# A change to a kernel

A Trainium2 kernel in raw Bass. Each change is traced through the code before it is run; then its result is given, and at the end why.

## The inputs

From the reference program:

~~~python
D_MODEL = 1024
BATCH = 1
SEQ = 256
DEPTH = 2
D_FF = 2816
A_HEADS = 8
A_KV_HEADS = 2
A_HEAD_DIM = 64
WINDOW = 128
A_BLOCK = 128
B_HEADS = 4
B_KEY_DIM = 128
B_VAL_DIM = 128
B_CHUNK = 64
C_HEADS = 16
C_Q_RANK = 256
C_KV_RANK = 256
C_NOPE = 64
C_ROPE = 32
C_V = 64
C_QBLOCK = 128
ROPE_THETA = 10000.0
LN_EPS = 1e-5
RMS_EPS = 1e-6
DEEPNORM_ALPHA = (2 * DEPTH) ** 0.25
DEEPNORM_BETA = (8 * DEPTH) ** -0.25
N_EVEN = (DEPTH + 1) // 2
N_ODD = DEPTH // 2
N_SUB = 3
A_Q_W = A_HEADS * A_HEAD_DIM
A_KV_W = A_KV_HEADS * A_HEAD_DIM
B_K_W = B_HEADS * B_KEY_DIM
B_V_W = B_HEADS * B_VAL_DIM
HYB_SPLITS = (A_Q_W, A_KV_W, A_KV_W, B_K_W, B_K_W, B_K_W, B_V_W, B_V_W)
HYB_IN = sum(HYB_SPLITS)
HYB_OUT = A_Q_W + B_V_W
MLA_DOWN = C_Q_RANK + C_KV_RANK + C_ROPE
F32 = jnp.float32
kernel_name = 'hybrid_swa_hgrn2_mla_macaron_deepnorm_adaln'
_drawn_inputs = setup_inputs
def setup_inputs(seed: int = 0) -> dict:
    key = jax.random.key(seed)
    ks = jax.random.split(key, 24)
    nrm = lambda k, shape, s: jax.random.normal(k, shape, F32) * s
    d = D_MODEL
    return {
        'x': nrm(ks[0], (BATCH, SEQ, d), 1.0),
        'c': nrm(ks[1], (BATCH, d), 1.0),
        'positions': jnp.broadcast_to(jnp.arange(SEQ, dtype=jnp.int32), (BATCH, SEQ)),
        'ada_w': nrm(ks[2], (DEPTH, d, N_SUB * 3 * d), 0.1 * d ** -0.5),
        'ada_b': nrm(ks[3], (DEPTH, N_SUB * 3 * d), 0.01),
        'ln_g': 1.0 + nrm(ks[4], (DEPTH, N_SUB, d), 0.01),
        'ln_b': nrm(ks[5], (DEPTH, N_SUB, d), 0.01),
        'ffn_w_gate': nrm(ks[6], (DEPTH, 2, d, D_FF), d ** -0.5),
        'ffn_w_up': nrm(ks[7], (DEPTH, 2, d, D_FF), d ** -0.5),
        'ffn_w_down': nrm(ks[8], (DEPTH, 2, D_FF, d), DEEPNORM_BETA * D_FF ** -0.5),
        'hyb_w_in': nrm(ks[9], (N_EVEN, d, HYB_IN), d ** -0.5),
        'hyb_w_out': nrm(ks[10], (N_EVEN, HYB_OUT, d), DEEPNORM_BETA * HYB_OUT ** -0.5),
        'attn_sink': nrm(ks[11], (N_EVEN, A_HEADS), 0.5),
        'hgrn_lb_logits': nrm(ks[12], (DEPTH + 1, B_K_W), 0.1),
        'hgrn_norm_w': 1.0 + nrm(ks[13], (N_EVEN, B_HEADS, B_VAL_DIM), 0.01),
        'mla_w_down': nrm(ks[14], (N_ODD, d, MLA_DOWN), d ** -0.5),
        'mla_q_norm': 1.0 + nrm(ks[15], (N_ODD, C_Q_RANK), 0.01),
        'mla_kv_norm': 1.0 + nrm(ks[16], (N_ODD, C_KV_RANK), 0.01),
        'mla_w_uq': nrm(ks[17], (N_ODD, C_Q_RANK, C_HEADS * (C_NOPE + C_ROPE)), C_Q_RANK ** -0.5),
        'mla_w_ukv': nrm(ks[18], (N_ODD, C_KV_RANK, C_HEADS * (C_NOPE + C_V)), C_KV_RANK ** -0.5),
        'mla_w_out': nrm(ks[19], (N_ODD, C_HEADS * C_V, d), DEEPNORM_BETA * (C_HEADS * C_V) ** -0.5),
    }
def setup_inputs(seed=0):
    import zlib
    import numpy as np
    out = dict(_drawn_inputs(seed))
    spreads = {}
    factors = {'ada_b': 6.899,
     'attn_sink': 8.0,
     'hgrn_lb_logits': 8.0,
     'hgrn_norm_w': 8.0,
     'mla_q_norm': 8.0,
     'mla_kv_norm': 8.0}
    for name, (base, spread) in spreads.items():
        noise = np.random.default_rng([zlib.crc32(name.encode()), seed]).standard_normal(out[name].shape)
        drawn = base * np.exp(spread * noise) if base else spread * noise
        out[name] = jnp.asarray(drawn.astype(out[name].dtype))
    for name, factor in factors.items():
        out[name] = (out[name] * factor).astype(out[name].dtype)
    return out
~~~

## The kernel

This version passes the check below. Parts that the changes do not touch are left out, as marked.

~~~python
import math
from contextlib import ExitStack
import numpy as np
import concourse.bass as bass
from concourse import mybir
F32 = mybir.dt.float32
F32R = mybir.dt.float32r
I32 = mybir.dt.int32
ALU = mybir.AluOpType
ACT = mybir.ActivationFunctionType
AX = mybir.AxisListType
P = 128
D = 1024
SEQ = 256
DFF = 2816
KD = D // P
NT = SEQ // P
# ... lines 18 to 25 left out
RING = 6
RAW = 3
SLOT = 2048
# ... lines 29 to 31 left out
def build(nc, A, out):
# ... lines 33 to 40 left out
    with ExitStack() as ctx:
        def sb(name, shape, dt=F32):
            return ctx.enter_context(nc.sbuf_tensor(name, shape, dt))
        def sem(name):
            return ctx.enter_context(nc.semaphore(name))
        w_raw = sb("w_raw", [P, RAW, SLOT])
        w_hi = sb("w_hi", [P, RING, SLOT], F32R)
        w_lo = sb("w_lo", [P, RING, SLOT], F32R)
        x = sb("x", [P, NT, D])
        hT_hi = sb("hT_hi", [P, KD, SEQ], F32R)
        hT_lo = sb("hT_lo", [P, KD, SEQ], F32R)
        gate_row = sb("gate_row", [P, D])
        spare_row = sb("spare_row", [P, D])
        c_row = sb("c_row", [P, D])
# ... lines 55 to 73 left out
        ada_raw = [arena[:, n:n + D] for n in (0, 1024, 2048, 4096, 5120, 6144)]
# ... lines 75 to 122 left out
        m_o = sb("m_o", [P, NT, D])
# ... lines 124 to 136 left out
        gate_dram = nc.dram_tensor("gate_scratch", (6, D), F32, kind="Internal").ap()
# ... lines 138 to 141 left out
        raw_full = [sem(f"raw_full{i}") for i in range(RAW)]
        hi_ready = sem("hi_ready")
        lo_ready = [sem(f"lo_ready{i}") for i in range(RING)]
        slot_free = [sem(f"slot_free{i}") for i in range(RING)]
        ada_full = [sem(f"ada_full{i}") for i in range(ADA_RING)]
        piece_done = sem("piece_done")
        consts_in = sem("consts_in")
        cond_in = sem("cond_in")
        cond_spread = sem("cond_spread")
# ... lines 151 to 156 stand in the diff
        head_f = sem("head_f")
        head_hi = sem("head_hi")
        head_h = sem("head_h")
        head_full = [sem(f"head_full{a}") for a in range(HEAD)]
# ... lines 161 to 166 stand in the diff
        mods_ready = sem("mods_ready")
        gate_ready = sem("gate_ready")
        gu_done = sem("gu_done")
        silu_done = sem("silu_done")
        hid_ready = sem("hid_ready")
        hid_tr = sem("hid_tr")
# ... lines 173 to 241 left out
        STAGE_PIECES = {0: (HEAD, 64), 2: (64, 100), 3: (100, 136), 5: (136, 144)}
# ... lines 243 to 249 left out
        def pieces_done(n):
            return n - sum(a < n for a in COLUMN)
        COLUMN = (1,)
        head_raw = [arena[:, n:n + D] for n in (7168, 8192, 9216)] + [gate_row[:, :]]
        head_raw += [m_o[:, h, :] for h in range(2)] + ada_raw
        head_raw += head_raw[0:4]
# ... lines 256 to 261 stand in the diff
            if s == 0 and i < BACK:
                return (Y[0][0], Y[0][1], Y[1][0], Y[1][1], G[0], G[1])[i]
            return G[i % 2]
        def up_slot(s, c, k):
            if s == 0 and c < 3:
                return c + 3 * (k // 4)
# ... lines 268 to 280 left out
            c, t = UNITS[i]
            if i < 17:
                return [] if t else [3 * (c + 1) + 1] if i else [3, 4]
            return {17: [30, 31], 18: [32], 19: [33]}.get(i, [])
        def pieces_of(s):
            if s not in STAGE_PIECES:
# ... lines 287 to 293 stand in the diff
            else:
                counts = [0 if i in (10, 17) else 4 if i == 11 else 2 for i in range(1, 20)]
            n = {}
            for i, count in enumerate(counts):
                n[1 + i] = range(a, a + count)
                a += count
# ... lines 300 to 307 left out
        FREES = {("proj", 3): 0, ("kT", 0): 2, ("proj", 6): 4, ("proj", 8): 6, ("A", 0): 8, ("A", 2): 10, ("A", 6): 12}
        def hybrid_plan():
# ... lines 310 to 313 left out
            yield from (("A", 0), ("M", 0), ("hi", 11), ("ln", 1), ("Y", 2), ("proj", 10), ("Z", 2), ("A", 1), ("O", 0),
                        ("M", 1), ("Y", 3), ("lo", 11), ("Z", 3), ("hi", 12), ("proj", 11), ("A", 2), ("O", 1), ("M", 2),
                        ("Y", 4))
            yield from attention_step(0, 8)
            yield from (("lo", 12), ("A", 3), ("O", 2), ("M", 3), ("Z", 4), ("Y", 5), ("hi", 13), ("proj", 12))
            yield from attention_step(1, 8)
            yield from (("O", 3), ("Z", 5), ("A", 4), ("M", 4), ("Y", 6))
            yield from attention_step(2, 8)
            yield from (("lo", 13), ("A", 5), ("O", 4), ("M", 5), ("Y", 7), ("hi", 14))
            yield from attention_step(3, 8)
            yield from (("Z", 6), ("Z", 7), ("proj", 13), ("hg", 0), ("hg", 1), ("A", 6), ("O", 5), ("M", 6))
            yield from attention_step(4, 8)
            yield from (("lo", 14), ("A", 7), ("O", 6), ("M", 7), ("hi", 15))
# ... lines 327 to 382 left out
        def mla_width(n):
            if n in (1, 2):
                return (7 * M_CQ, M_CQ)[n - 1]
            return (768, 1024)[(n + 1) % 2] if 3 <= n < MOUT else SLOT
# ... lines 387 to 389 left out
        def slot_size(j):
# ... lines 391 to 393 left out
            return SLOT
# ... lines 395 to 420 left out
        def entry_count(quarters, s, t):
            return (s - 1) * (len(quarters[0]) + len(quarters[1])) + t * len(quarters[0])
        def turned(k):
            n = k // 4 * 2 + k % 2
            return slice(n * P, (n + 1) * P)
        block = ctx.enter_context(nc.Block())
# ... lines 427 to 439 stand in the diff
                if a < HEAD:
                    if a >= 12:
                        piece_used(a - 12)
                    sp.dma_start(head_raw[a], A["ada_w"][s, n]).then_inc(head_full[a], 16)
                    return
                piece_used(a - ADA_RING if a - ADA_RING >= HEAD else 6 + a % ADA_RING)
                sp.dma_start(ada_raw[a % ADA_RING], A["ada_w"][s, n]).then_inc(ada_full[a % ADA_RING], 16)
            def piece_used(a):
                if a in COLUMN:
                    sp.wait_ge(piece_col, COLUMN.index(a) + 1)
                else:
                    sp.wait_ge(piece_done, pieces_done(a + 1))
            def first_half(q, c):
                j, h = 3 * (q // 2) + c, q % 2
                if j >= RAW and h == 0:
                    sp.wait_ge(lo_half, j - RAW + 1)
                elif j >= RAW:
# ... lines 457 to 467 stand in the diff
                    first, end = STAGE_PIECES[s]
                    ahead = 2 if s == last_sub else ADA_RING
                    def behind_lo(n):
                        if base[s] + n + RAW < ALL_SLOTS:
                            load(base[s] + n + RAW)
                    def behind_piece(a):
# ... lines 474 to 488 stand in the diff
                        behind_piece(first + 4)
                    else:
                        if s != 3:
                            sp.wait_ge(n_ready, 2 * s)
                        for a in range(first, min(first + ahead, end)):
                            ada_piece(a)
                    pieces = pieces_of(s)
                    for i in range(BACK if s == 0 else 0, 20):
                        if i == 18:
                            behind_lo(31)
# ... lines 499 to 501 left out
                        for n in mid_slots(i):
                            behind_lo(n)
                        if i == 0:
                            behind_lo(2)
                        for n in end_slots(i):
                            if n != 31:
                                behind_lo(n)
                        for a in todo[2:]:
                            behind_piece(a)
                    behind_lo(34)
                else:
                    if kind == "mla":
                        with nc.allow_non_contiguous_dma(reason="few words"):
                            for v, w in enumerate((A["mla_q_norm"], A["mla_kv_norm"])):
                                sp.dma_start(norm_col[:, 2 * v:2 * v + 2], w[0].rearrange("(k p) -> p k", p=P))\
                                    .then_inc(mla_in, 16)
                    for j in range(base[s] + RAW + 2, base[s + 1] + RAW + 2):
                        load(j)
            sp.wait_ge(x_ready, 2 * last_sub + 1)
            sp.dma_start(out[0, 0:P, :], x[:, 0, :]).then_inc(out_done, 16)
            for half in range(2):
                c = slice(half * 512, half * 512 + 512)
                sp.wait_ge(x_ready, 2 * last_sub + 2 + half)
                sp.dma_start(out[0, P:2 * P, c], x[:, 1, c]).then_inc(out_done, 16)
            sp.wait_ge(out_done, 48)
        @block.gpsimd
        def _(pool):
# ... lines 529 to 532 left out
            def gate_load(s):
                if s > 0:
                    pool.wait_ge(n_ready, 2 * s)
                pool.wait_ge(gate_out, 16 * (s + 1))
                pool.dma_start(gate_row[:, :], gate_dram[s:s + 1, :].broadcast_to([P, D])).then_inc(gate_ready, 16)
            step(nc.gpsimd.memset(ident[:, :], 0.0))
            step.wait()
            nc.gpsimd.affine_select(out=ident[:, :], in_=ident[:, :], compare_op=ALU.not_equal, fill=1.0,
                                    base=0, pattern=[[-1, P]], channel_multiplier=1).then_inc(ident_ready, 1)
# ... lines 542 to 551 stand in the diff
                    if subs[s][0] == "hyb":
                        pool.wait_ge(o_ready, 4)
                    elif subs[s][0] == "mla":
                        pool.wait_ge(o_ready, O0 + 4)
                    if s > 0:
                        pool.wait_ge(x_ready, 2 * s)
                    for v, w in enumerate((A["ln_g"], A["ln_b"])):
                        pool.dma_start(ln_rows[:, v, :], w[l, sub:sub + 1, :].broadcast_to([P, D]))\
# ... lines 560 to 567 left out
            for s, (kind, _, _) in enumerate(subs):
# ... lines 569 to 574 left out
                if kind == "hyb":
# ... lines 576 to 578 left out
                    pool.dma_start(pos_row, A["positions"].broadcast_to([P, SEQ])).then_inc(mix_in, 16)
                    with nc.allow_non_contiguous_dma(reason="256 words"):
                        pool.dma_start(pos_col[:, :], A["positions"][0].rearrange("(t p) -> p t", p=P))\
                            .then_inc(mix_in, 16)
                    pool.dma_start(sink_cols[:, :], A["attn_sink"].broadcast_to([P, 8])).then_inc(mix_in, 16)
# ... lines 584 to 598 left out
                    for stage, m in hybrid_plan():
# ... lines 600 to 611 left out
                        elif stage == "hg" and m == 1:
                            pool.wait_ge(hA_done, 7)
                            pool.dma_start(norm_row, A["hgrn_norm_w"].rearrange("o h n -> o (h n)").broadcast_to([P, 512]))\
# ... lines 615 to 634 left out
                                                    neg_half[:, 0:1].broadcast_to([P, 2]), ALU.pow).then_inc(rms_ready, 1)
                ln_tail(s)
        @block.scalar
        def _(act):
            def split_hi(j0, parts=(0, 1)):
                if j0 >= ALL_SLOTS:
# ... lines 641 to 649 stand in the diff
                        act.wait_ge(proj_done, P0 + free_by_piece(old))
# ... lines 651 to 659 stand in the diff
                if t == 0:
                    act.wait_ge(mods_ready, s)
                act.wait_ge(h_ready, 4 * u)
                own, other = entry_count(ENTRY_ACT, s, t), entry_count(ENTRY_DVE, s, t)
                for q in range(4):
                    if q in ENTRY_ACT[t]:
# ... lines 666 to 676 left out
                    nc.scalar.activation(hT_hi[:, 2 * q:2 * q + 2, t * P:(t + 1) * P],
                                         scratch[:, q * 256:q * 256 + 256].rearrange("p (k n) -> p k n", k=2), ACT.Copy)\
                        .then_inc(h_hi_ready, 1)
            def attention_exp(m):
                act.wait_ge(s_max, m + 1)
                for a in range(2):
# ... lines 683 to 695 stand in the diff
                    act.wait_ge(raw_first[j], 16)
                else:
                    act.wait_ge(raw_full[j % RAW], 16 * (j // RAW + 1))
                part = slice(h * SLOT // 2, (h + 1) * SLOT // 2)
# ... lines 700 to 705 stand in the diff
                else:
                    act.wait_ge(n_tr, 4)
                for t in range(NT):
                    area, n = (scratch, scratch2)[t], 2 * q + t + 1
                    for k in (2 * q, 2 * q + 1):
                        op = nc.scalar.activation(area[:, k * P:(k + 1) * P], first_block(t, k), ACT.Identity,
                                                  bias=mod_B[:, 0, k:k + 1], scale=mod_G[:, 0, k:k + 1])
                    op.then_inc(head_f, 1)
                    act.wait_ge(head_f, n)
                    op = nc.scalar.activation(hT_hi[:, 2 * q:2 * q + 2, t * P:(t + 1) * P],
                                              area[:, 2 * q * P:(2 * q + 2) * P].rearrange("p (k n) -> p k n", k=2), ACT.Copy)
                    if q < 3:
# ... lines 718 to 724 stand in the diff
                    def silu(i):
                        act.wait_ge(gu_done, ffn_units[s] + i + 1)
                        if s == 0 and 2 <= i < BACK:
                            act.wait_ge(hid_ready, i - 1)
                        nc.scalar.activation(sg[:, i % 2, :], unit_bank(s, i)[:, 0:CW], ACT.Silu).then_inc(silu_done, 1)
                    def take_hi(i):
# ... lines 731 to 743 stand in the diff
                            silu(i)
                            take_hi(i - 1)
                            split_hi(5 + i)
                        take_hi(5)
                        split_hi(11)
                    for i in range(BACK if s == 0 else 0, LAST + 1):
                        silu(i)
                        if i == 0:
                            enter(s, 1)
                        for n in mid_slots(i):
                            split_hi(base[s] + n)
                        if i == 20:
                            split_hi(base[s] + 34)
                        take_hi(i)
                        for n in end_slots(i):
                            split_hi(base[s] + n)
                if kind == "mla":
                    for stage, m in mla_plan():
                        if stage == "enter":
                            enter(s, 1)
                        elif stage in ("split", "hi"):
                            split_hi(base[s] + m[0], m[1:])
# ... lines 766 to 771 left out
                        elif stage in ("kv_out", "cq_out"):
# ... lines 773 to 776 left out
                            nc.scalar.activation(c_nat[:, t, M_FIRST[v]:M_FIRST[v] + width], bank[:, 0:width], ACT.Copy)                                .then_inc(c_out, 1)
                            nc.scalar.activation(bank[:, 256:512] if v else cq_square[t], bank[:, 0:256], ACT.Square,
                                                 accum_out=ssq[:, 2 * t + v:2 * t + v + 1]).then_inc(proj_read, 1)
                        elif stage == "cn":
# ... lines 781 to 784 left out
                            for n in range(2):
                                k = 2 * v + n
                                op = nc.scalar.activation(hT_hi[:, k, t * P:(t + 1) * P], c_bank(t, v)[:, n * P:(n + 1) * P],
                                                          ACT.Copy, scale=norm_col[:, k:k + 1])
                            op.then_inc(c_hi, 1)
                        elif stage == "uq":
# ... lines 791 to 796 left out
                            nc.scalar.activation(q_nat[:, t, :, :], mla_bank(stage, m)[:, 0:384].rearrange("p (h n) -> p h n", h=4),
                                                 ACT.Copy, scale=rms[:, 2 * t:2 * t + 1]).then_inc(proj_read, 1)
                        elif stage == "ukv":
# ... lines 800 to 807 left out
                            nc.scalar.activation(k_nat[:, t, :, 0:64], kv[:, :, 0:64], ACT.Copy, scale=own)
                            nc.scalar.activation(v_nat[g][:, t, :].rearrange("p (h n) -> p h n", h=4), kv[:, :, 64:128],
                                                 ACT.Copy, scale=own).then_inc(proj_read, 1)
# ... lines 811 to 821 left out
                        elif stage == "V":
# ... lines 823 to 825 left out
                            for a in range(2):
                                h = 4 * g + 2 * p + a
                                op = nc.scalar.activation(m_o[:, t, h * 64:h * 64 + 64], banks[5][:, a * 64:a * 64 + 64],
                                                          ACT.Copy, scale=rden[:, m % 4, a:a + 1])
                            op.then_inc(o_att, 1)
                        elif stage == "owin":
# ... lines 832 to 835 left out
                            nc.scalar.activation(hT_hi[:, 4 * half:4 * half + 4, t * P:(t + 1) * P],
                                                 banks[6 + t][:, :].rearrange("p (k n) -> p k n", k=4), ACT.Copy)\
                                .then_inc(o_hi, 1)
                if kind == "hyb":
                    for stage, m in hybrid_plan():
# ... lines 841 to 843 left out
                        elif stage in ("split", "hi"):
                            split_hi(base[s] + m)
# ... lines 846 to 851 left out
                        elif stage == "proj" and m < 13:
# ... lines 853 to 856 left out
                            if g == 0:
                                kk = bank[:, 0:128].rearrange("p (g n) -> p g n", g=2)
                                for c in range(2):
                                    nc.scalar.activation(k_dup[:, t, :, c * 64:c * 64 + 64], kk, ACT.Copy)
                                op = nc.scalar.activation(va[:, t, :], bank[:, 128:256], ACT.Copy)
                            elif g == 1:
                                op = nc.scalar.activation(hv[:, t, :], bank[:, :], ACT.Copy)
# ... lines 864 to 867 left out
                            elif g == 5:
                                op = nc.scalar.activation(qT[:, 2 * t:2 * t + 2, :], pair, ACT.Copy, scale=0.125)
                            else:
                                op = nc.scalar.activation(hg_gate[0], bank[:, :], ACT.Copy)
# ... lines 872 to 898 left out
                        elif stage == "P":
# ... lines 900 to 902 left out
                            nc.scalar.activation(win_pT[:, m % 2, :], banks[4][:, :], ACT.Copy).then_inc(pT_ready, 1)
                        elif stage == "V":
# ... lines 905 to 907 left out
                            for a in range(2):
                                h = 2 * p + a
                                op = nc.scalar.activation(o_win[:, t, h * 64:h * 64 + 64],
                                                          banks[1][:, a * 64:a * 64 + 64], ACT.Copy,
# ... lines 912 to 916 left out
                        elif stage == "hT":
                            act.wait_ge(o_tr, m + 2)
                            nc.scalar.activation(hT_hi[:, 4:8, m * P:(m + 1) * P],
                                                 banks[6 + m][:, :].rearrange("p (k n) -> p k n", k=4), ACT.Copy)\
                                .then_inc(o_hi, 1)
                        elif stage == "owin":
                            act.wait_ge(o_tr, OWIN[m] + 1)
                            nc.scalar.activation(hT_hi[:, 0:4, m * P:(m + 1) * P],
                                                 banks[(5, 2)[m]][:, :].rearrange("p (k n) -> p k n", k=4), ACT.Copy)\
                                .then_inc(o_hi, 1)
                if s < last_sub:
                    enter(s + 1, 0)
                    split_hi(base[s + 1] + 2)
        @block.vector
        def _(dve):
            step = Count(dve, dve_step)
            def split_lo(j0, parts=(0, 1)):
                if j0 >= ALL_SLOTS:
                    return
# ... lines 936 to 942 stand in the diff
            def ada_piece(a):
                if a < HEAD:
                    dve.wait_ge(head_full[a], 16)
                else:
                    dve.wait_ge(ada_full[a % ADA_RING], 16 * ((a - HEAD) // ADA_RING + 1))
                raw = head_raw[a] if a < HEAD else ada_raw[a % ADA_RING]
                nc.vector.scalar_tensor_tensor(out=raw, in0=raw, scalar=1.0, in1=c_row[:, :], op0=ALU.mult, op1=ALU.mult,
                                               accum_out=mod_col[:, a:a + 1]).then_inc(piece_done, 1)
                s, n = divmod(a, PIECES)
                if s > 0 and n == HEAD - 1:
                    mods(s)
                if n == PIECES - 1:
                    gate_cols(s)
# ... lines 956 to 991 left out
                added(s, 1)
                norm(s, 1, None if early else lambda: entry_lo(s + 1, 0, 3))
            def of_pieces(tile, s, first, count, each=1):
                return tile[:, s * PIECES + first:s * PIECES + first + (count - 1) * each + 1:each]
            ada_bias = cols[:, 108:252]
            def mods_of_first(q):
# ... lines 998 to 1003 stand in the diff
                    nc.vector.scalar_tensor_tensor(out=mod_G[:, 0, 1:2], in0=of_pieces(mod_col, 0, 3, 1), scalar=1.0,
                                                   in1=of_pieces(ada_bias, 0, 3, 1), op0=ALU.add, op1=ALU.add)
                else:
                    nc.vector.scalar_tensor_tensor(out=mod_G[:, 0, j], in0=of_pieces(mod_col, 0, 4 * q + 1, 2, 2), scalar=1.0,
                                                   in1=of_pieces(ada_bias, 0, 4 * q + 1, 2, 2), op0=ALU.add, op1=ALU.add)
                nc.vector.tensor_tensor(mod_B[:, 0, j], of_pieces(mod_col, 0, 4 * q, 2, 2),
                                        of_pieces(ada_bias, 0, 4 * q, 2, 2), ALU.add).then_inc(first_mods, 1)
            def split_lo_half(q, c):
                j, h = 3 * (q // 2) + c, q % 2
                dve.wait_ge((hi_half, hi_ready)[h], j + 1)
                part = slice(h * SLOT // 2, (h + 1) * SLOT // 2)
                nc.vector.tensor_tensor(w_lo[:, j, part], w_raw[:, j % RAW, part], w_hi[:, j, part].bitcast(F32), ALU.subtract)\
                    .then_inc((lo_half, lo_ready[j])[h], 1)
# ... lines 1017 to 1365 left out
                        t, half = m
                        out_lo(O0 + 2 * half + t, 4 * half, banks[6 + t], t)
            def out_lo(n, k0, bank, t):
                dve.wait_ge(o_hi, n + 1)
                hi = hT_hi[:, k0:k0 + 4, t * P:(t + 1) * P]
                nc.vector.tensor_tensor(hT_lo[:, k0:k0 + 4, t * P:(t + 1) * P],
# ... lines 1372 to 1378 stand in the diff
                mods_of_first(q)
                split_lo_half(q, 0)
                for t in range(NT):
                    area = (scratch, scratch2)[t]
                    if q < 3:
                        dve.wait_ge(head_hi, 2 * q + t + 1)
                    else:
                        dve.wait_ge(h_hi_ready, 4 * t + 4)
                    op = nc.vector.tensor_tensor(hT_lo[:, 2 * q:2 * q + 2, t * P:(t + 1) * P],
                                                 area[:, 2 * q * P:(2 * q + 2) * P].rearrange("p (k n) -> p k n", k=2),
                                                 hT_hi[:, 2 * q:2 * q + 2, t * P:(t + 1) * P].bitcast(F32), ALU.subtract)
                    if q < 3:
# ... lines 1391 to 1398 stand in the diff
                    def hidden(i):
                        dve.wait_ge(silu_done, ffn_units[s] + i + 1)
                        if s == 0 and 2 <= i < BACK:
                            dve.wait_ge(hid_tr, i - 1)
                        nc.vector.tensor_tensor(hid[:, i % 2, :], sg[:, i % 2, :], unit_bank(s, i)[:, CW:2 * CW], ALU.mult)\
                            .then_inc(hid_ready, 1)
                    def take_lo(i):
                        dve.wait_ge(fT_hi_ready, ffn_units[s] + i + 1)
                        nc.vector.tensor_tensor(fT_lo[:, i % 2, :], T[i % 2][:, 0:CW], fT_hi[:, i % 2, :].bitcast(F32),
                                                ALU.subtract).then_inc(fT_ready, 1)
# ... lines 1409 to 1415 stand in the diff
                        take_lo(0)
# ... lines 1417 to 1422 stand in the diff
                        for i in (4, 5):
                            hidden(i)
                            take_lo(i - 1)
                            split_lo(5 + i)
                            ada_piece(first + i - 2)
                        take_lo(5)
                        split_lo(11)
                        ada_piece(first + 4)
                    for i in range(BACK if s == 0 else 0, 20):
# ... lines 1432 to 1438 left out
                        for a in todo[:2]:
                            ada_piece(a)
# ... lines 1441 to 1450 left out
                        for a in todo[2:]:
                            ada_piece(a)
# ... lines 1453 to 1478 left out
        def _(pe):
# ... lines 1480 to 1492 left out
            def slot_wait(j0):
                pe.wait_ge(lo_ready[j0 % RING], j0 // RING + 1)
            def freed(j0):
                return slot_free[j0 % RING]
            def owed(s):
                return freed(base[s] - 1) if s > 0 else None
            def out_project(s, i, t, slots, rows, inputs, qs=(0, 1)):
# ... lines 1500 to 1505 left out
                def part(q, half):
                    k, w = 2 * rows[i] + q, slice(q * D + half * 512, q * D + half * 512 + 512)
                    tok = slice(t * P, (t + 1) * P)
                    return product(out_banks(s, t)[half][:, :], hT_hi[:, k, tok], hT_lo[:, k, tok], w_hi[:, j0 % RING, w],
                                   w_lo[:, j0 % RING, w], i == 0 and q == 0, i == 3 and q == 1)
# ... lines 1511 to 1525 left out
            def mla(s):
                for stage, m in mla_plan():
# ... lines 1528 to 1531 left out
                    elif stage in ("kv", "cq"):
# ... lines 1533 to 1535 left out
                        for k in range(KD):
# ... lines 1537 to 1545 left out
                            mm = product(bank[:, 0:width], hT_hi[:, k, tok], hT_lo[:, k, tok],
                                         w_hi[:, j0 % RING, w], w_lo[:, j0 % RING, w], k == 0, k == KD - 1,
                                         owed(s) if (stage, t, k) == ("kv", 0, 0) else None)
                        mm.then_inc(proj_done, 1)
                    elif stage in M_SLOT:
# ... lines 1551 to 1564 left out
                        for k in range(2):
                            w, tok = slice(k * width, (k + 1) * width), slice(t * P, (t + 1) * P)
                            mm = product(bank[:, 0:width], hT_hi[:, 2 * v + k, tok], hT_lo[:, 2 * v + k, tok],
                                         w_hi[:, j0 % RING, w], w_lo[:, j0 % RING, w], k == 0, k == 1)
# ... lines 1569 to 1625 left out
                    elif stage == "owin":
# ... lines 1627 to 1632 left out
                        for k in range(4):
                            c = (4 * half + k) * P
                            mm = nc.tensor.transpose(banks[6 + t][:, k * P:(k + 1) * P], m_o[:, t, c:c + P], ident[:, :])
# ... lines 1636 to 1643 left out
            def hybrid(s):
                for stage, m in hybrid_plan():
# ... lines 1646 to 1648 left out
                    b = m % 2 if stage in ("A", "O", "S", "P") else None
# ... lines 1650 to 1653 left out
                    elif stage == "proj":
                        g, t = PIECE[m]
                        width = HG[g][1]
                        per = SLOT // width
# ... lines 1658 to 1660 left out
                        if g in HG_T:
                            for h in range(2):
                                for k in range(KD):
# ... lines 1664 to 1667 left out
                                    mm = product(bank[:, h * SEQ:(h + 1) * SEQ], w_hi[:, j0 % RING, w], w_lo[:, j0 % RING, w],
# ... lines 1669 to 1672 left out
                        else:
                            for k in range(KD):
# ... lines 1675 to 1681 left out
                                mm = product(bank[:, 0:width], hT_hi[:, k, tok], hT_lo[:, k, tok], w_hi[:, j0 % RING, w],
                                             w_lo[:, j0 % RING, w], k == 0, k == KD - 1, frees if k == 0 else None)
# ... lines 1684 to 1695 left out
                    elif stage == "A":
# ... lines 1697 to 1701 left out
                        first, second = slice(0, 64), slice(64, 128)
# ... lines 1703 to 1709 left out
                        if m < 4:
                            block_of(first, slice(64, 128), kend[0], qdec[1])
                            block_of(first, slice(256, 384), kend[0], q_far[b][:, 0:128])
                            block_of(second, slice(256, 320), kend[1], qdec[2])
                            block_of(second, slice(320, 384), kend[1], q_far[b][:, 128:192])
                            mm = block_of(first, slice(192, 256), kend[2], qdec[3])
                        else:
                            block_of(second, slice(128, 192), kend[3], qdec[2])
                            block_of(second, slice(256, 384), kend[3], q_far[b][:, 64:192])
                            block_of(first, slice(320, 384), kend[2], qdec[1])
                            block_of(first, slice(256, 320), kend[2], q_far[b][:, 0:64])
# ... lines 1721 to 1781 left out
                        mm.then_inc(o_tr, 1)
                    elif stage == "out":
                        i, t, *q = m
                        if m == (0, 0):
                            pe.wait_ge(proj_read, 14)
                        out_project(s, i, t, HOUT, range(4), {0: OWIN[t] + 1, 2: t + 2}, q or (0, 1))
# ... lines 1788 to 1795 stand in the diff
                    mm.then_inc(head_tr, 1)
                else:
                    mm.then_inc(n_tr, 2)
            def column():
                pe.wait_ge(cond_col, 1)
                pe.wait_ge(head_full[1], 16)
# ... lines 1802 to 1805 left out
            def up_quarter(q, i, frees=None):
# ... lines 1807 to 1813 left out
                if t == 0:
                    if q % 2 == 0:
                        pe.wait_ge(lo_half, j0 + 1)
                    else:
                        slot_wait(j0)
                for k in (2 * q, 2 * q + 1):
                    w = slice((k % 4) * 512, (k % 4 + 1) * 512)
                    tok = slice(t * P, (t + 1) * P)
                    mm = product(unit_bank(0, i)[:, :], hT_hi[:, k, tok], hT_lo[:, k, tok], w_hi[:, j0, w], w_lo[:, j0, w],
# ... lines 1823 to 1836 left out
            for s, (kind, _, _) in enumerate(subs):
                if kind == "ffn":
                    def up(i):
                        c, t = UNITS[i]
                        for k in range(KD):
# ... lines 1842 to 1851 left out
                            mm = product(G[i % 2][:, :], hT_hi[:, k, tok], hT_lo[:, k, tok],
                                         w_hi[:, j0 % RING, w], w_lo[:, j0 % RING, w], k == 0, k == KD - 1,
# ... lines 1854 to 1863 left out
                    def down(i, halves=(0, 1), frees=None):
# ... lines 1865 to 1870 left out
                        for half in halves:
                            for q in range(2):
                                w = slice(q * D + half * 512, q * D + half * 512 + 512)
                                mm = product(Y[t][half][:, :], fT_hi[:, i % 2, q * P:(q + 1) * P],
                                             fT_lo[:, i % 2, q * P:(q + 1) * P], w_hi[:, j0 % RING, w],
                                             w_lo[:, j0 % RING, w], c == 0 and q == 0, c == NCH - 1 and q == 1,
# ... lines 1877 to 1922 left out
def _laid_out(inputs):
    n = DEPTH * N_SUB
    def pieces(a):
        a = a.reshape(n, 3, D, -1)
# ... lines 1927 to 1930 left out
    def ffn(l, half, ahead=0):
        gate, up, down = (np.asarray(inputs[f"ffn_w_{k}"])[l, half] for k in ("gate", "up", "down"))
        chunks = []
        for c in range(0, DFF, CW):
            both = np.concatenate([gate[:, c:c + CW], up[:, c:c + CW]], axis=1)
            chunks.append((tiles(both[:D // 2]), tiles(both[D // 2:]), tiles(down[c:c + CW])))
# ... lines 1937 to 1940 left out
    def columns(a, c, width):
        rows = SLOT // width * P
        return (tiles(a[r:r + rows, c:c + width]) for r in range(0, a.shape[0], rows))
    def hybrid():
        for c, width in ((512, 256), (2304, 512), (768, 512), (1280, 512), (1792, 512), (0, 512), (2816, 512)):
            yield from columns(np.asarray(inputs["hyb_w_in"])[0], c, width)
        yield from columns(np.asarray(inputs["hyb_w_out"])[0], 0, D)
    def latent():
# ... lines 1949 to 1956 left out
        yield from columns(np.asarray(inputs["mla_w_out"])[0], 0, D)
    slots = [*ffn(0, 0, 3), *hybrid(), *ffn(0, 1), *ffn(1, 0), *latent(), *ffn(1, 1)]
    packed = np.zeros((len(slots), P, SLOT), np.float32)
    for j, slot in enumerate(slots):
        packed[j, :, :slot.shape[1]] = slot
    w = np.asarray(inputs["ada_w"]).reshape(DEPTH, D, N_SUB * 3, D).transpose(0, 2, 3, 1)
# ... lines 1963 to 1966 left out
    ada[0, 1] = ada[0, 1].reshape(P, KD, P).transpose(2, 1, 0).reshape(P, D)
    return {**inputs, "ada_w": ada, "w": packed, "cols": np.concatenate(rows).T}
def kernel(**inputs):
# ... lines 1970 to 1980 left out
    out = nc.dram_tensor("out_0_dram", (1, SEQ, D), F32, kind="ExternalOutput").ap()
# ... lines 1982 to 1984 left out
~~~

## The check

Each version is built for the chip and then run in the instruction-level simulator with its race detector on. The run must end, and the outputs must be finite and agree with the reference within bounds. A version can fail by a data race, a semaphore race, a deadlock, NaN or inf, wrong values, a read of memory that it has not written, or a refusal by the build. The simulator fills memory that was never written with NaN and refuses most reads of bytes that still belong to an earlier tile.

## Change 1, to the kernel above

~~~diff
--- before.py
+++ after.py
@@ -151,6 +151,8 @@
         cond_col = sem("cond_col")
         piece_col = sem("piece_col")
         raw_first = [sem(f"raw_first{j}") for j in range(6)]
+        raw_apart = sem("raw_apart")
+        raw_ahead = [sem(f"raw_ahead{j}") for j in (7, 8)]
         hi_half = sem("hi_half")
         lo_half = sem("lo_half")
         head_tr = sem("head_tr")
@@ -161,6 +163,7 @@
         gate_col_ready = sem("gate_col_ready")
         gate_out = sem("gate_out")
         x_in = [sem(f"x_in{t}") for t in range(NT)]
+        x_rest = [sem(f"x_rest{t}") for t in range(NT)]
         ident_ready = sem("ident_ready")
         cond_ready = sem("cond_ready")
         first_mods = sem("first_mods")
@@ -256,6 +259,9 @@
         def first_block(t, k):
             n = (2 * t + k % 2) * P
             return T[1][:, n:n + P]
+        APART = 6
+        def raw_of(j):
+            return m_o.rearrange("p t n -> p (t n)") if j == APART else w_raw[:, j % RAW, :]
         def units_of(s):
             return FIRST_UNITS if s == 0 else UNITS
         def unit_bank(s, i):
@@ -287,7 +293,7 @@
                 return {}
             a, end = STAGE_PIECES[s]
             if s == 0:
-                counts = [0, 0, 0, 0, 0] + [3] * 9 + [4] + [3] * 4
+                counts = [0, 0, 0, 0, 0] + [3, 4] * 5 + [3, 1, 2, 2]
                 a += 5
             elif s == 5:
                 counts = [1] * KD
@@ -427,13 +433,15 @@
         @block.sync
         def _(sp):
             def load(j):
-                if j >= RAW:
+                if j == APART + RAW:
+                    sp.wait_ge(lo_ready[APART - RAW], 1)
+                elif j >= RAW:
                     sp.wait_ge(lo_ready[(j - RAW) % RING], (j - RAW) // RING + 1)
                 n = slot_size(j) // 2
                 for h in range(2):
                     load_half(j, h, n, raw_full[j % RAW])
             def load_half(j, h, n, full):
-                sp.dma_start(w_raw[:, j % RAW, h * n:h * n + n], A["w"][j, :, h * n:h * n + n]).then_inc(full, 16)
+                sp.dma_start(raw_of(j)[:, h * n:h * n + n], A["w"][j, :, h * n:h * n + n]).then_inc(full, 16)
             sp.dma_start(spare_row[0:1, :], A["c"]).then_inc(cond_in, 16)
             def ada_piece(a):
                 s, n = divmod(a, PIECES)
@@ -457,11 +465,17 @@
                     sp.wait_ge(lo_ready[j - RAW], 1)
                 load_half(j, h, SLOT // 2, (raw_first[j], raw_full[j % RAW])[h])
             for q in range(4):
-                for n in (1, 0, 2) if q == 0 else (0, 1, 2):
-                    ada_piece(4 * q + n)
-                first_half(q, 0)
-                ada_piece(4 * q + 3)
-                first_half(q, 1)
+                if q == 0:
+                    for n in (1, 0, 2, 3):
+                        ada_piece(n)
+                    first_half(0, 0)
+                    first_half(0, 1)
+                else:
+                    for n in range(3):
+                        ada_piece(4 * q + n)
+                    first_half(q, 0)
+                    first_half(q, 1)
+                    ada_piece(4 * q + 3)
                 first_half(q, 2)
             for s, (kind, l, half) in enumerate(subs):
                 if kind == "ffn":
@@ -474,15 +488,20 @@
                         if a + ahead < end:
                             ada_piece(a + ahead)
                     if s == 0:
-                        ada_piece(first)
-                        ada_piece(first + 1)
-                        for c in range(3):
-                            load(6 + c)
-                            ada_piece(first + 2 + c)
-                        ada_piece(first + 5)
+                        piece_used(5)
+                        for h in range(2):
+                            load_half(APART, h, SLOT // 2, raw_apart)
+                        for j in (7, 8):
+                            sp.wait_ge(lo_half, j - 2)
+                            load_half(j, 0, SLOT // 2, raw_ahead[j - 7])
+                        for j in (7, 8):
+                            sp.wait_ge(lo_ready[j - RAW], 1)
+                            load_half(j, 1, SLOT // 2, raw_full[j % RAW])
+                        for n in range(3):
+                            ada_piece(first + 2 * n)
+                            ada_piece(first + 2 * n + 1)
+                            load(9 + n)
                         behind_piece(first)
-                        for n in (6, 7, 8):
-                            behind_lo(n)
                         for n in range(3):
                             behind_piece(first + 1 + n)
                             behind_lo(9 + n)
@@ -542,10 +561,12 @@
             nc.gpsimd.memset(neg_half[:, :], -0.5).then_inc(ident_ready, 1)
             nc.gpsimd.memset(scratch[0:1, 0:P], 1.0).then_inc(ident_ready, 1)
             pool.dma_start(cols[:, :], A["cols"]).then_inc(consts_in, 16)
-            pool.dma_start(x[:, 1, :], A["x"][0, P:2 * P, :]).then_inc(x_in[1], 16)
+            pool.dma_start(x[:, 1, 0:2 * P], A["x"][0, P:2 * P, 0:2 * P]).then_inc(x_in[1], 16)
             for n in range(16):
                 op = nc.gpsimd.memset(freq[:, n:n + 1], float(np.float32(10000.0) ** np.float32(-n / 16)))
             op.then_inc(freq_ready, 1)
+            pool.wait_ge(cond_ready, 1)
+            pool.dma_start(x[:, 1, 2 * P:D], A["x"][0, P:2 * P, 2 * P:D]).then_inc(x_rest[1], 16)
             def ln_tail(s):
                 def rows():
                     l, sub = divmod(s, N_SUB)
@@ -641,9 +662,14 @@
                     return
                 n = slot_size(j0)
                 if parts == (1,):
-                    nc.scalar.activation(w_hi[:, j0 % RING, n // 2:n], w_raw[:, j0 % RAW, n // 2:n], ACT.Copy).then_inc(hi_ready, 1)
+                    nc.scalar.activation(w_hi[:, j0 % RING, n // 2:n], raw_of(j0)[:, n // 2:n], ACT.Copy).then_inc(hi_ready, 1)
                     return
-                act.wait_ge(raw_full[j0 % RAW], 32 * (j0 // RAW))
+                if j0 == APART:
+                    act.wait_ge(raw_apart, 32)
+                else:
+                    if j0 in (7, 8):
+                        act.wait_ge(raw_ahead[j0 - 7], 16)
+                    act.wait_ge(raw_full[j0 % RAW], 32 * (j0 // RAW) - (16 if j0 % RAW else 32))
                 if j0 >= RING:
                     old = j0 - RING
                     if free_by_piece(old):
@@ -651,9 +677,9 @@
                     else:
                         act.wait_ge(slot_free[old % RING], sum(not free_by_piece(j) for j in range(old % RING, old + 1, RING)))
                 if parts == (0,):
-                    nc.scalar.activation(w_hi[:, j0 % RING, 0:n // 2], w_raw[:, j0 % RAW, 0:n // 2], ACT.Copy)
+                    nc.scalar.activation(w_hi[:, j0 % RING, 0:n // 2], raw_of(j0)[:, 0:n // 2], ACT.Copy)
                     return
-                nc.scalar.activation(w_hi[:, j0 % RING, 0:n], w_raw[:, j0 % RAW, 0:n], ACT.Copy).then_inc(hi_ready, 1)
+                nc.scalar.activation(w_hi[:, j0 % RING, 0:n], raw_of(j0)[:, 0:n], ACT.Copy).then_inc(hi_ready, 1)
             def enter(s, t):
                 u = 2 * s + t
                 act.wait_ge(n_tr, 2 * u + 1)
@@ -683,13 +709,14 @@
                     op = nc.scalar.activation(win_s[:, m % 2, a, :], win_s[:, m % 2, a, :], ACT.Exp,
                                               bias=neg_max[:, m % 2, a:a + 1], accum_out=den[:, m % 4, a:a + 1])
                 op.then_inc(s_exp, 1)
-            act.dma_start(x[:, 0, :], A["x"][0, 0:P, :]).then_inc(x_in[0], 16)
+            act.dma_start(x[:, 0, 0:2 * P], A["x"][0, 0:P, 0:2 * P]).then_inc(x_in[0], 16)
             act.wait_ge(cond_spread, 1)
             for half in range(2):
                 op = nc.scalar.activation(c_row[:, half * 512:half * 512 + 512], G[half][:, :], ACT.Silu)
             op.then_inc(cond_ready, 1)
             act.wait_ge(consts_in, 16)
             nc.scalar.activation(cond[:, :], cond[:, :], ACT.Silu).then_inc(cond_col, 1)
+            act.dma_start(x[:, 0, 2 * P:D], A["x"][0, 0:P, 2 * P:D]).then_inc(x_rest[0], 16)
             def split_hi_half(q, c):
                 j, h = 3 * (q // 2) + c, q % 2
                 if h == 0:
@@ -700,6 +727,8 @@
                 nc.scalar.activation(w_hi[:, j, part], w_raw[:, j % RAW, part], ACT.Copy).then_inc((hi_half, hi_ready)[h], 1)
             for q in range(4):
                 split_hi_half(q, 0)
+                if q > 0:
+                    split_hi_half(q, 1)
                 act.wait_ge(first_mods, q + 1)
                 if q < 3:
                     act.wait_ge(head_tr, 2 * q + 2)
@@ -718,7 +747,8 @@
                         op.then_inc(head_hi, 1)
                     else:
                         op.then_inc(h_hi_ready, 4)
-                split_hi_half(q, 1)
+                    if q == 0 and t == 0:
+                        split_hi_half(q, 1)
                 split_hi_half(q, 2)
             for s, (kind, _, _) in enumerate(subs):
                 if kind == "ffn":
@@ -731,13 +761,14 @@
                         act.wait_ge(hid_tr, ffn_units[s] + i + 1)
                         nc.scalar.activation(fT_hi[:, i % 2, :], T[i % 2][:, 0:CW], ACT.Copy).then_inc(fT_hi_ready, 1)
                     if s == 0:
-                        for i in range(2):
-                            silu(i)
-                            split_hi(6 + i)
+                        split_hi(6)
+                        silu(0)
+                        silu(1)
+                        split_hi(7)
+                        split_hi(8)
                         take_hi(0)
                         silu(2)
                         take_hi(1)
-                        split_hi(8)
                         silu(3)
                         take_hi(2)
                         for i in (4, 5):
@@ -936,7 +967,7 @@
                 dve.wait_ge(hi_ready, j0 + 1)
                 n = slot_size(j0)
                 c = slice(parts[0] * n // 2, (parts[-1] + 1) * n // 2)
-                op = nc.vector.tensor_tensor(w_lo[:, j0 % RING, c], w_raw[:, j0 % RAW, c], w_hi[:, j0 % RING, c].bitcast(F32),
+                op = nc.vector.tensor_tensor(w_lo[:, j0 % RING, c], raw_of(j0)[:, c], w_hi[:, j0 % RING, c].bitcast(F32),
                                              ALU.subtract)
                 if parts[-1] == 1:
                     op.then_inc(lo_ready[j0 % RING], 1)
@@ -998,6 +1029,7 @@
                 j = slice(2 * q, 2 * q + 2)
                 dve.wait_ge(piece_done, pieces_done(4 * q + 4))
                 if q == 0:
+                    dve.wait_ge(consts_in, 16)
                     dve.wait_ge(piece_col, 1)
                     nc.vector.scalar_tensor_tensor(out=mod_G[:, 0, 0:1], in0=T[0][:, 0:1], scalar=1.0,
                                                    in1=of_pieces(ada_bias, 0, 1, 1), op0=ALU.add, op1=ALU.add)
@@ -1372,7 +1404,6 @@
                                         bank[:, :].rearrange("p (k n) -> p k n", k=4), hi.bitcast(F32),
                                         ALU.subtract).then_inc(o_ready, 1)
             dve.wait_ge(cond_ready, 1)
-            dve.wait_ge(consts_in, 16)
             for q in range(4):
                 for a in (0, 2, 3) if q == 0 else range(4 * q, 4 * q + 4):
                     ada_piece(a)
@@ -1391,8 +1422,7 @@
                         op.then_inc(head_h, 1)
                     else:
                         op.then_inc(h_ready, 4)
-                split_lo_half(q, 1)
-                split_lo_half(q, 2)
+                    split_lo_half(q, 1 + t)
             for s, (kind, _, _) in enumerate(subs):
                 if kind == "ffn":
                     pieces = pieces_of(s)
@@ -1409,7 +1439,6 @@
                     if s == 0:
                         first = STAGE_PIECES[0][0]
                         hidden(0)
-                        ada_piece(first)
                         split_lo(6)
                         hidden(1)
                         split_lo(7)
@@ -1417,6 +1446,7 @@
                         hidden(2)
                         take_lo(1)
                         split_lo(8)
+                        ada_piece(first)
                         hidden(3)
                         take_lo(2)
                         ada_piece(first + 1)
@@ -1788,8 +1818,10 @@
             def enter_first(q, t):
                 if q == 0:
                     pe.wait_ge(x_in[t], 16)
-                elif t == 0:
-                    pe.wait_ge(head_f, 2 * q)
+                else:
+                    pe.wait_ge(x_rest[t], 16)
+                    if t == 0:
+                        pe.wait_ge(head_f, 2 * q)
                 for k in (2 * q, 2 * q + 1):
                     mm = nc.tensor.transpose(first_block(t, k), x[:, t, k * P:(k + 1) * P], ident[:, :])
                 if q < 3:
~~~

### Trace

1. The hunks, in order.
 - New semaphores: `raw_apart`, `raw_ahead` (two), `x_rest` (two).
 - `APART = 6` and `raw_of(j)`: raw slot 6 moves from `w_raw[:, 0, :]` into `m_o`, all others stay.
 - `pieces_of(0)` counts change.
 - Sync: the `load` wait for j=9, the destination in `load_half`, the issue order in the four head quarters, and the stage-0 prologue for slots 6 to 11 and pieces 16 to 21.
 - Pool and ACT: x is loaded as columns 0:256 (`x_in`) and 256:1024 (`x_rest`). Pool first waits `cond_ready`.
 - ACT `split_hi`: new counts. The head splits and stage-0 splits are reordered.
 - DVE `split_lo` reads `raw_of`. The `consts_in` wait moves, half splits go inside the t loop, and piece 16 goes after `split_lo(8)`.
 - PE `enter_first` waits `x_rest` for q>0.

2. Shapes of the new buffer. `m_o` is `[P, NT, D]` with NT·D = 2·1024 = 2048 = SLOT, so "p t n -> p (t n)" gives [128, 2048] fp32, the shape and type of a `w_raw` slot. The view is contiguous and starts at partition 0, as does `w_hi`. ACT reads it and DVE reads it with `w_hi`, both in SBUF in the same quadrant. No SBUF is added. `rearrange` is called on the tensor itself, not on a slice. That is a legal form in the programming model.

3. Is `m_o` free when slot 6 arrives? `head_raw[4]` and `head_raw[5]` are its halves, used by pieces 4 and 5. The DMA follows `piece_used(5)`, that is `piece_done >= pieces_done(6)` = 6 − 1 = 5. DVE increments in the order 0, 2, 3, 4, 5, so 5 means both in-place products finished. The printed later writers of `m_o` are in the MLA stage, which follows slot 6's use by way of `lo_ready[0]` and PE. Left-out lines may name `m_o` too; the printed ones show no clash.

4. Do the `raw_full` counts agree with who increments them? The first six slots put only the second half on `raw_full`: after j=0..5 each of the three stands at 32.
 - j=6: both halves go to `raw_apart`, wait 32. Closed.
 - j=7: the first half goes to `raw_ahead[0]` (16), the second makes `raw_full[1]` 48; the wait is 64−16 = 48. j=8 likewise on `raw_full[2]`.
 - j=9: `raw_full[0]` 32+32 = 64; the wait is 96−32 = 64.
 - j=10: 48+32 = 80; the wait is 96−16 = 80. j=12: 96; the wait is 128−32 = 96.
 Each later slot adds 32 on both sides. The Trainium skill's DMA page warns that two DMAs in flight on one semaphore can fill each other's count. Here a wait always takes the sum of everything issued, and the next load on that semaphore waits for the previous slot's `lo_ready`.

5. Are the `w_raw` bytes free before the overwrite?
 - Slot 7's first half replaces slot 4's: `wait_ge(lo_half, 5)`. DVE increments `lo_half` for j=0,1,2 at q=0 and 3,4,5 at q=2, so 5 is j=4. Slot 8 waits for 6, that is j=5.
 - Second halves wait `lo_ready[4]` and `lo_ready[5]`, incremented by the q=3 halves.
 - Slot 9 goes to `w_raw[:, 0]`, whose last tenant is now slot 3: `wait_ge(lo_ready[3], 1)`.
 - Slot 10 waits `lo_ready[1] >= 2` (slot 7), slot 11 `lo_ready[2] >= 2`, slot 12 `lo_ready[3] >= 2` (slot 9).
 ACT's read of a raw half precedes DVE's through `hi_half` or `hi_ready`, so the DVE increment covers it.

6. Can the new head order deadlock? At q=0 ACT runs c=0, t=0, c=1, t=1, c=2. DVE runs c=0, t=0, c=1, t=1, c=2, so each DVE wait meets an ACT step already behind it. At q>0 ACT runs c=0, c=1, t=0, t=1, c=2, with c=1 only earlier. The j order in `hi_half` and `hi_ready` stays 1 to 6.
 ACT's early c=1 at q=2 needs `raw_first[4]`, whose load waits `lo_half >= 2`, from q=0. At q=3 slot 4's second half waits `lo_ready[1]`, from q=1. Piece 15 is issued after it and waits only for piece 3. DVE's pieces 12 to 15 therefore depend on nothing later. No cycle.

7. The stage-0 prologue. Sync: slot 6, 7, 8, pieces 16, 17, load 9, pieces 18, 19, load 10, pieces 20, 21, load 11, piece 22 and so on. Pieces 16 to 21 wait for head pieces 10, 11, 6, 7, 8, 9, all earlier on DVE.
 DVE: hidden 0, lo 6, hidden 1, lo 7, take 0, hidden 2, take 1, lo 8, piece 16, hidden 3, take 2, piece 17. ACT: hi 6, silu 0, silu 1, hi 7, hi 8, take 0, silu 2.
 Could hi 6, now before silu 0, wait for a slot that PE frees only after silu? `up_slot` is c + 3·(k//4), so slots 0 to 2 serve q=0 and q=1 only, before the units complete. The exact freeing matmul is in left-out lines. `take_lo(0)` needs `take_hi(0)`, which follows hi 8. Hi 8 needs `lo_ready[5]`, from the head. Load 10 waits lo 7 while piece 18 is already issued. The order runs forward.

8. Removed loads: `behind_lo` 6, 7, 8 gave loads 9, 10, 11; these are the explicit `load(9 + n)`. Then `behind_lo(9..11)` gives 12 to 14. Nothing is skipped or doubled.

9. Piece counts: [0]·5 + 35 + 8 = 43 over 19 entries; with the five prologue pieces that is 48 = 64 − 16. DVE's prologue takes 16, 17, then 18, 19, 20, and the loop starts at 21. Units 6 and 7 take 21–23 and 24–27; 27 is issued behind piece 21, in unit 6. The final units 18 and 19 take 60–63. Piece 39 (`mods(1)`) moves from unit 12 to 11 and piece 47 (`gate_cols(1)`) from 14 to 13. Their bodies and PE's side are left out, a residual doubt.

10. Split x. Columns 0:256 are k=0,1, read at q=0 behind `x_in[t]`. All of k=2..7 is read at q≥1 behind `x_rest[t]` for each t, not only t=0. The old `head_f` wait at t=0 remains. DVE's residual use of x follows PE's products, so it follows PE's waits. Pool's `cond_ready` wait comes after its memsets and consts DMA, which are what PE and ACT need to reach `cond_ready`, so no cycle arises.

11. `consts_in` on DVE: the pieces 0, 2, 3 before `mods_of_first(0)` read `raw` and `c_row` (behind `cond_ready`) and write `mod_col`. The first read of `ada_bias` = `cols` comes after the new wait.

12. Weighing: no printed line shows an unordered access, a wrong count or a cycle. The riskiest new access is the slot-6 DMA into `m_o`, closed by `piece_used(5)` on entry and by `act.wait_ge(raw_apart, 32)` before the read. Next is slot 9's shortened wait, closed by `lo_ready[APART - RAW]`. What remains is in left-out lines: the gate and modulation timing, and any other user of `m_o`. The version is expected to pass.

Verdict before the run: it passes the check (chance of passing: 82 in 100).

### Result

The version passed the check. It also gave the right result on a Trainium2 chip.

## Why change 1 passed

A near version failed with a semaphore race:

~~~text
SemaphoreRace: SP (I-97) increments semaphore 101:raw_full1 from 32 to 48 and is not ordered after Activation (I-1068)'s wait for it >= 32, which can be met by SP (I-88) (incremented it to 32) and also by this update: on hardware the wait may pass after either.
~~~

From that version to this one:

~~~diff
--- before.py
+++ after.py
@@ -153,4 +153,5 @@
         raw_first = [sem(f"raw_first{j}") for j in range(6)]
         raw_apart = sem("raw_apart")
+        raw_ahead = [sem(f"raw_ahead{j}") for j in (7, 8)]
         hi_half = sem("hi_half")
         lo_half = sem("lo_half")
@@ -493,5 +494,5 @@
                         for j in (7, 8):
                             sp.wait_ge(lo_half, j - 2)
-                            load_half(j, 0, SLOT // 2, raw_full[j % RAW])
+                            load_half(j, 0, SLOT // 2, raw_ahead[j - 7])
                         for j in (7, 8):
                             sp.wait_ge(lo_ready[j - RAW], 1)
@@ -667,5 +668,7 @@
                     act.wait_ge(raw_apart, 32)
                 else:
-                    act.wait_ge(raw_full[j0 % RAW], 32 * (j0 // RAW - (j0 % RAW == APART % RAW)))
+                    if j0 in (7, 8):
+                        act.wait_ge(raw_ahead[j0 - 7], 16)
+                    act.wait_ge(raw_full[j0 % RAW], 32 * (j0 // RAW) - (16 if j0 % RAW else 32))
                 if j0 >= RING:
                     old = j0 - RING
~~~

The easiest place to break was the early load of the first halves of slots 7 and 8. Sync issues them behind `sp.wait_ge(lo_half, j - 2)`, which DVE meets at q=2. ACT waits for slot 4's second half only at q=3, in `split_hi_half`: `act.wait_ge(raw_full[j % RAW], 16 * (j // RAW + 1))`, that is `raw_full1` >= 32.

The near version put the early half on `raw_full[j % RAW]`. The message names the result: I-97 takes `raw_full1` from 32 to 48, not ordered after I-1068's wait for 32, which I-88 is meant to meet. By the counts, I-97 (32 to 48) is slot 7's first half and I-88 (to 32) is slot 4's second, since slots 1 and 4 put only their second halves on `raw_full1`. An increment that a `>=` wait did not count but that could help meet it must be ordered after the wait or after the increments that it counted; here the early half is ordered after neither. The Trainium skill's DMA page supports the hazard: two DMAs in flight on one semaphore can fill each other's count, so ACT could read words not yet landed.

Here the early halves use `raw_ahead[j - 7]`. The next increment of `raw_full1` is slot 7's second half, behind `sp.wait_ge(lo_ready[j - RAW], 1)`. `lo_ready[4]` follows DVE's q=3 half, hence ACT's `hi_ready` increment and its wait. ACT's waits for slot 7 become 16 on `raw_ahead[0]` and 64 − 16 = 48 on `raw_full1`. Slot 8 is alike on `raw_full[2]`.

The trace in hindsight. Step 4 decided it: it counted `raw_ahead` and `raw_full` separately and gave the ordering, "the next load on that semaphore waits for the previous slot's `lo_ready`". One reason in step 10 is false: ACT does not need the consts DMA to reach `cond_ready`, because its `act.wait_ge(consts_in, 16)` comes after the `cond_ready` increment. The step's conclusion that no cycle arises still holds. Recounted: 48, 48, 64, 80 and 96 for slots 7, 8, 9, 10 and 12; 43 + 5 = 48 pieces.

Step 12 ranked `m_o` and slot 9 as riskiest and passed over the early halves, where the near version broke. Step 5 had `lo_half` >= 5 but did not set it against ACT's q=3 wait.

Steps 3, 7 and 9 left open other users of `m_o`, the freeing matmul, and the `mods` and `gate_cols` timing; step 10's use of x by DVE also rested on left-out lines. The pass, in the simulator and on a chip, settles these for this version.

To carry over. When a load is issued earlier behind a weaker wait, check that its semaphore has no pending wait from an older load that the new increment could meet before all the increments which that wait counts; a separate semaphore for the early part removes that.
